# A change to a kernel

A Trainium2 kernel in raw Bass. Each change is traced through the code before it is run; then its result is given, and at the end why.

## The inputs

From the reference program:

~~~python
D_MODEL = 1024
BATCH = 1
SEQ = 256
DEPTH = 2
HEAD_DIM = 64
GROUP_W = D_MODEL // 4
MIX_W = 4 * GROUP_W
DIFF_HEADS = GROUP_W // HEAD_DIM
DIFF_QK_DIM = HEAD_DIM // 2
CONV_W = GROUP_W
CONV_KERNEL = 31
GMLP_HEADS = GROUP_W // HEAD_DIM
GMLP_W = GROUP_W
CHUNK = 128
FOX_HEADS = GROUP_W // HEAD_DIM
FOX_W = GROUP_W
D_FF = ((8 * D_MODEL // 3 + 127) // 128) * 128
Q_BLOCK = 128
N_MOD = 9
EPS = 1e-6
NEG_INF = -1e30
DIFF_Q0 = 0
DIFF_K0 = DIFF_Q0 + DIFF_HEADS * 2 * DIFF_QK_DIM
DIFF_V0 = DIFF_K0 + DIFF_HEADS * 2 * DIFF_QK_DIM
CONV0 = DIFF_V0 + DIFF_HEADS * HEAD_DIM
GMLP0 = CONV0 + 2 * CONV_W
FOX_Q0 = GMLP0 + 2 * GMLP_W
FOX_K0 = FOX_Q0 + FOX_W
FOX_V0 = FOX_K0 + FOX_W
FOX_F0 = FOX_V0 + FOX_W
IN_COLS = FOX_F0 + FOX_HEADS
HG_HEADS = 4
HG_DK = 128
HG_DV = 128
HG_WIDTH = HG_HEADS * HG_DK
HG_CHUNK = 64
AT_HEADS = 8
AT_KV_HEADS = 2
AT_HEAD_DIM = 64
AT_WIDTH = AT_HEADS * AT_HEAD_DIM
AT_KV_WIDTH = AT_KV_HEADS * AT_HEAD_DIM
WINDOW = 128
ATT_BLOCK = 128
def setup_inputs(seed=0):
    out = dict(first_inputs(seed))
    for name, value in second_inputs(seed + 1).items():
        if name != "x":
            out[name + "_2"] = value
    return out
def setup_inputs(seed=0):
    import zlib
    import numpy as np
    out = dict(_drawn_inputs(seed))
    spreads = {}
    factors = {'diff_qk_g': 5.321,
     'diff_out_g': 3.071,
     'conv_b': 4.621,
     'conv_norm_g': 3.65,
     'conv_norm_b': 8.0,
     'gmlp_norm_g': 7.01,
     'gmlp_norm_b': 8.0,
     'fox_qk_g': 8.0}
    for name, (base, spread) in spreads.items():
        noise = np.random.default_rng([zlib.crc32(name.encode()), seed]).standard_normal(out[name].shape)
        drawn = base * np.exp(spread * noise) if base else spread * noise
        out[name] = __import__('jax').numpy.asarray(drawn.astype(out[name].dtype))
    for name, factor in factors.items():
        out[name] = (out[name] * factor).astype(out[name].dtype)
    return out
~~~

## The kernel

This version passes the check below. Parts that the changes do not touch are left out, as marked.

~~~python
from contextlib import ExitStack
import concourse.bass as bass
from concourse import mybir
ALU = mybir.AluOpType
ACT = mybir.ActivationFunctionType
AX = mybir.AxisListType
F32 = mybir.dt.float32
F32R = mybir.dt.float32r
BF16 = mybir.dt.bfloat16
I32 = mybir.dt.int32
U8 = mybir.dt.uint8
P = 128
# ... lines 13 to 18 left out
PARTS = ("ffn", "mix", "ffn")
SUBS = 12
EVENTS = (4, 1)
class Steps:
    def __init__(self, eng, sem):
        self.eng, self.sem, self.k = eng, sem, 0
    def __call__(self, ins):
        ins.then_inc(self.sem, 1)
        self.k += 1
        self.eng.wait_ge(self.sem, self.k)
def program(nc, x, c, ada_w, ada_b, norm_g, ffn1_w_in, ffn1_w_out, ffn2_w_in, ffn2_w_out, w_in, w_out,
# ... lines 30 to 33 left out
    LAYERS, D, NADA = ada_w.shape
    S = x.shape[1]
    KC = D // P
    DFF = ffn1_w_out.shape[1]
    GROUPS = DFF // 256
    UNIT = 2048
    LOADED = 64
    CONVK = conv_w.shape[1]
    FFN_UNITS = 3 * GROUPS
    UNITS = {("ffn", 0): FFN_UNITS, ("ffn", 1): FFN_UNITS, ("mix", 0): 15, ("mix", 1): 27}
    NU = [sum(UNITS[(p, b)] for p in PARTS) for b in range(2)]
    assert all(n % 3 == 0 for n in NU) and S == 256 and D == 1024 and LAYERS == 2
    with ExitStack() as ctx:
# ... lines 47 to 50 left out
        whi = sb("whi", [P, 3, UNIT], F32R)
        wlo = sb("wlo", [P, 3, UNIT], F32R)
        xh = sb("xh", [P, KC, S], F32R)
        xl = sb("xl", [P, KC, S], F32R)
        hidh = sb("hidh", [P, 2, S], F32R)
        hidl = sb("hidl", [P, 2, S], F32R)
        sq8 = sb("sq8", [P, 2048])
        u8 = sb("u8", [P, 2048])
        gain = sb("gain", [P, D])
        shift = sb("shift", [P, D])
# ... lines 61 to 66 left out
        ident = sb("ident", [P, P])
# ... lines 68 to 78 left out
        condT = sb("condT", [P, 3, KC])
# ... lines 80 to 101 left out
        xs = u8[:, :].rearrange("p (a d) -> p a d", a=2)
        hid32 = u8[:, 0:512].rearrange("p (a f) -> p a f", a=2)
# ... lines 104 to 107 left out
        lasth, lastl = xh[:, 0:4, P:2 * P], xl[:, 0:4, P:2 * P]
# ... lines 109 to 158 left out
        ps = ctx.enter_context(nc.psum_tensor("ps", [P, 8, 512], F32))
        ACC, PVB, XT, HT, MB = 2, 5, 6, 6, 7
        def sem(name):
            return ctx.enter_context(nc.semaphore(name))
        raw_loaded = [sem(f"raw_loaded{i}") for i in range(3)]
        hi_done, lo_done, unit_used = sem("hi_done"), sem("lo_done"), sem("unit_used")
        x_loaded, c_loaded, out_stored = sem("x_loaded"), sem("c_loaded"), sem("out_stored")
        stage_loaded, smalls_loaded = sem("stage_loaded"), sem("smalls_loaded")
        ada0_loaded = [sem(f"ada0_loaded{i}") for i in range(3)]
        ada0_used = sem("ada0_used")
        adag_loaded, adag_used = sem("adag_loaded"), sem("adag_used")
        adam_loaded = [sem(f"adam_loaded{i}") for i in range(2)]
        adam_used = sem("adam_used")
        acc_zeroed, acc_init, accg_init = sem("acc_zeroed"), sem("acc_init"), sem("accg_init")
        mod_summed, mod_read = sem("mod_summed"), sem("mod_read")
        gate0_summed, gate0_read = sem("gate0_summed"), sem("gate0_read")
        gain_loaded, gate_loaded = sem("gain_loaded"), sem("gate_loaded")
        consts_ready, consts2_ready, dconsts_ready = sem("consts_ready"), sem("consts2_ready"), sem("dconsts_ready")
        stage_turned, prm_ready, cond_ready = sem("stage_turned"), sem("prm_ready"), sem("cond_ready")
        ws_turned = sem("ws_turned")
        dve_step, pe_step, act_step, pool_step = sem("dve_step"), sem("pe_step"), sem("act_step"), sem("pool_step")
        sp_waited, pool_waited, dve_waited = sem("sp_waited"), sem("pool_waited"), sem("dve_waited")
        act_setup = sem("act_setup")
        acc_done, h_ready, sq_ready, ysq_ready = sem("acc_done"), sem("h_ready"), sem("sq_ready"), sem("ysq_ready")
        xs_ready, xt_done, xh_ready, x_ready = sem("xs_ready"), sem("xt_done"), sem("xh_ready"), sem("x_ready")
# ... lines 184 to 189 stand in the diff
        mix_names = ("convsig", "conv_in", "conv_done", "foxqk_sq", "foxqk_r", "foxqk", "diffqk_sq", "diffqk",
                     "fx", "fl", "foxcum", "scores", "scores_read", "nmax", "probs", "pnorm", "pturned", "pt",
                     "pv", "outh", "o", "gu_sq", "gu_t", "gu_e", "gu", "lnv", "lny", "gv", "gmix", "dout_sq",
                     "gmixed", "cmean", "cvar_sq", "cexp", "cy", "dout", "craw",
                     "sq", "lam", "sigm", "silu", "hz", "hz1", "hz2", "hz3", "hz4", "ld", "le", "lx", "lmm", "sunk", "esink",
                     "hpv", "hsq", "gates", "branch", "mixed", "mixh", "hcum")
        s = {n: sem(n) for n in mix_names}
        def cols8(w, l, at, n=256):
            return w.rearrange("l (c p) n -> l p c n", p=P)[l, :, :, at:at + n]
        def half4(w, l, half, at):
            v = w.rearrange("l (h c p) n -> (l h) p c n", c=4, p=P)
            return v[2 * l + half:2 * l + half + 1, :, :, bass.ds(at, 256)].rearrange("l p c n -> p (l c) n")
# ... lines 202 to 210 left out
        def as4(t, j):
            return t[:, j, :].rearrange("p (c n) -> p c n", c=4)
        class Layer:
# ... lines 214 to 223 left out
            def ffn(self, j):
                return 2 * (2 * self.b + self.l) + j // 2
# ... lines 226 to 235 left out
        def acc_ready(eng, n, a):
            if a:
                eng.wait_ge(unit_used, LAST[n] + 4)
# ... lines 239 to 287 left out
        def _(sp):
# ... lines 289 to 291 left out
            for k in range(KC):
# ... lines 293 to 303 left out
            for L in layers():
                for kind, j, k0 in parts(L.b):
                    n, l = L.sub(j), L.l
                    m = n + 1 if n < 5 else 0
                    if kind == "ffn":
# ... lines 309 to 315 left out
                        def gu(k, half, at, i=0):
                            t = as4(raw, k % 3)
                            load(L, k, [(t[:, :, 0:256], half4(wg, l, half, at)),
                                        (t[:, :, 256:512], half4(wu, l, half, at + ug))], i)
                        def tile_of(two, odd, t):
# ... lines 321 to 323 left out
                            src = ada_chunks[bass.ds(2 * two + ((m // 3) * KC + odd), 1), :,
# ... lines 325 to 327 left out
                        def group(i, two=None, odd=0):
# ... lines 329 to 335 left out
                            load(L, k0 + 4, whole(as2, k0 + 4, rows2(wd, l, i, GROUPS)), i)
# ... lines 337 to 345 left out
                        if m:
                            group(0)
                            with sp.Fori(0, KC // 2) as two:
                                group(2 * two + 1, two, 0)
                                group(2 * two + 2, two, 1)
                            group(GROUPS - 2)
                        else:
                            with sp.Fori(0, GROUPS - 1) as i:
                                group(i)
                        load(L, k0 + FFN_UNITS - 1, whole(as2, k0 + FFN_UNITS - 1, rows2(wd, l, GROUPS - 1, GROUPS)))
                        continue
                    def tiles(i):
                        for q in (2 * i - 6, 2 * i - 5):
                            if 0 <= q < 24:
# ... lines 360 to 362 left out
                                sp.dma_start(adam[:, q % 2, :], ada_chunks[(m // 3) * KC + q // 3, :, at:at + 1024]
# ... lines 364 to 376 left out
                    else:
# ... lines 378 to 386 left out
                        for g in range(2):
                            load(L, k0 + 19 + g, whole(as4, k0 + 19 + g, cols4(w_branch_hgrn_2, l, 512 * g)))
                        for q in range(2):
                            k = k0 + 21 + q
                            v = w_branch_attn_2.rearrange("l (g c d) n -> l g d c n", g=2, c=4)
                            load(L, k, [(as4(raw, k % 3)[64 * g:64 * g + 64], v[l, g, :, :, 512 * q:512 * q + 512])
# ... lines 393 to 430 left out
        SUMS = (0, 4) + tuple(4 + 6 * i for i in range(1, 6))
        @block.tensor
        def _(pe):
            def mm3(o, wh, wl, ah, al, start, stop, **kw):
                pe.matmul(o, wh, al, start=start, stop=False, **kw)
                pe.matmul(o, wl, ah, start=False, stop=False, **kw)
                return pe.matmul(o, wh, ah, start=False, stop=stop, **kw)
            def tok3(o, ah, al, wh, wl, start=False, stop=False, **kw):
                pe.matmul(o, al, wh, start=start, stop=False, **kw)
                pe.matmul(o, ah, wl, start=False, stop=False, **kw)
                return pe.matmul(o, ah, wh, start=False, stop=stop, **kw)
            def split_ready(L, k, i=0):
                pe.wait_ge(lo_done, L.unit(k, i) + 4)
            st = Steps(pe, pe_step)
            pe.drain().then_inc(unit_used, 3)
            pe.wait_ge(consts_ready, 1)
            pe.wait_ge(stage_loaded, STAGES * 16)
            for t, n in enumerate(STAGE_ROWS):
                ins = pe.transpose(ps[:, 7, t * P:t * P + n], stage[0:n, t, :], ident[0:n, 0:n])
            ins.then_inc(stage_turned, 1)
            pe.wait_ge(smalls_loaded, SMALLS * 16)
            for i in range(8):
                ins = pe.transpose(ps[:, 4 + i // 4, (i % 4) * P:(i % 4) * P + P], wsn[:, i, :], ident[:, :])
# ... lines 454 to 456 left out
            pe.wait_ge(ada0_used, KC)
# ... lines 458 to 460 left out
            def modulation(m, q):
                if q == 0:
                    pe.wait_ge(adam_used, 24 * m + 2)
                pe.wait_ge(mod_read, SUMS[m] + q)
                pe.matmul(ps[:, sumb(m), :], ones_row[:, :], acc[:, 512 * q:512 * q + 512], start=True,
                          stop=True).then_inc(mod_summed, 1)
            def gate0(q):
                if q == 0:
                    pe.wait_ge(adag_used, KC + 1)
                    pe.wait_ge(mod_read, SUMS[1] + 6)
                else:
                    pe.wait_ge(gate0_read, q)
                pe.matmul(ps[:, MB, :], ones_row[:, :], accg[:, 512 * q:512 * q + 512], start=True,
                          stop=True).then_inc(gate0_summed, 1)
            def turn_x(n, a, f):
                pe.wait_ge(xs_ready, 4 * n + 2 * a + f + 1)
                if a:
                    pe.wait_ge(x_ready, 4 * n + f + 1)
                for q in range(4):
                    ins = pe.transpose(ps[:, XT + f, q * P:q * P + P],
# ... lines 481 to 497 stand in the diff
                        for a in range(2):
                            ins = pe.transpose(ps[:, HT, f * S + a * P:f * S + a * P + P],
                                               hid32[:, a, f * P:f * P + P], ident[:, :])
                    ins.then_inc(ht_done, 1)
                def down(k, a, fs=(0, 1), last=False):
                    wh, wl = as2(whi, k % 3), as2(wlo, k % 3)
                    t = slice(a * P, a * P + P)
# ... lines 505 to 529 stand in the diff
                    ki = 0 if isinstance(i, int) else i
                    between = sums or (lambda q: None)
                    split_ready(L, k + 2, ki)
                    pe.wait_ge(h32_ready, 2 * (g0 + g) + 1)
                    gate_up(k + 2, 0, 0)
                    between(0)
                    pe.wait_ge(h32_ready, 2 * (g0 + g) + 2)
                    gate_up(k + 2, 1, 0).then_inc(unit_used, 1)
                    between(1)
                    turn_hid(g)
                    split_ready(L, k + 3, ki)
                    gate_up(k + 3, 0, 1).then_inc(gu_ready, 1)
                    between(2)
# ... lines 543 to 549 stand in the diff
                    between(4)
                    down(k + 4, 1).then_inc(unit_used, 1)
                    between(5)
                with pe.Fori(0, GROUPS - 3) as i:
                    group(i, None, None)
                k = k0 + 3 * (GROUPS - 3)
# ... lines 556 to 568 stand in the diff
                if gates:
                    for b in range(3):
                        ins = pe.matmul(ps[:, 2 + b, :], zerow[:, 0:P], zerow[:, :], start=True, stop=True,
                                        skip_group_check=True)
                    st(ins)
                last = None
# ... lines 575 to 595 left out
            def turn(L, t, probs):
                pe.wait_ge(s["pnorm"], seq(L, TURNS, t + 1))
                for h in range(4):
                    for b in range(3):
                        ins = pe.transpose(turned[:, (3 * h + b) * P:(3 * h + b + 1) * P],
                                           probs[:, h, b * P:b * P + P], ident[:, :])
# ... lines 602 to 661 left out
            def mix(L, n, j, k0):
                for a in range(2):
                    for f in range(2):
                        turn_x(n, a, f)
                units = ZU2
                for i, (_, _, form) in enumerate(units):
                    k = k0 + i
                    split_ready(L, k)
                    if i >= 2:
                        pe.wait_ge(z_copied[L.b], L.l * NZ[L.b] + i - 1)
                    wh, wl = as8(whi, k % 3), as8(wlo, k % 3)
                    for f in range(1 if form == "F" else 2):
                        o = ps[:, i % 2, f * S:f * S + S]
                        natural = form == "N" or (form == "K" and f == 1)
                        if form == "K" and f == 1:
                            for a in range(2):
                                for kc in range(KC):
                                    ins = mm3(o[:, a * P:a * P + P], xh[:, kc, a * P:a * P + P],
                                              xl[:, kc, a * P:a * P + P], wh[:, kc, P:2 * P], wl[:, kc, P:2 * P],
                                              start=(kc == 0), stop=(kc == KC - 1))
                        elif natural:
                            for kc in range(KC):
                                ins = mm3(o, xh[:, kc, f * P:f * P + P], xl[:, kc, f * P:f * P + P],
                                          wh[:, kc, :], wl[:, kc, :], start=(kc == 0), stop=(kc == KC - 1))
                        else:
                            for kc in range(KC):
                                if i == 0 and f == 0 and kc % 4 == 0:
                                    pe.wait_ge(x_ready, 4 * n + 3 + kc // 4)
                                ins = mm3(o, wh[:, kc, f * P:f * P + P], wl[:, kc, f * P:f * P + P],
                                          xh[:, kc, :], xl[:, kc, :], start=(kc == 0), stop=(kc == KC - 1))
                    ins.then_inc(unit_used, 1)
# ... lines 693 to 697 left out
                for q in range(4):
                    k = at + q
                    split_ready(L, k)
# ... lines 701 to 704 left out
                    wh, wl = as4(whi, k % 3), as4(wlo, k % 3)
                    for r in range(4):
                        for kc in range(4):
                            x0 = 4 * (q // 2) + kc
                            ins = mm3(br_bank[q][:, r * S:r * S + S], wh[:, kc, r * P:r * P + P],
                                      wl[:, kc, r * P:r * P + P], xh[:, x0, :], xl[:, x0, :],
                                      start=(kc == 0), stop=(kc == 3))
                    ins.then_inc(unit_used, 1)
                pe.wait_ge(s["mixed"], 8 * L.l + 8)
                at += 4
                def project(u, a):
                    k = at + u
                    split_ready(L, k)
                    wh, wl = as2(whi, k % 3), as2(wlo, k % 3)
                    t = slice(a * P, a * P + P)
                    for f in range(2):
                        for b in range(2):
                            ins = tok3(ps[:, ACC + 2 * a + b, :], xh[:, 2 * u + f, t], xl[:, 2 * u + f, t],
                                       wh[:, f, 512 * b:512 * b + 512], wl[:, f, 512 * b:512 * b + 512],
# ... lines 724 to 726 left out
                project(0, 1).then_inc(unit_used, 1)
                project(1, 0)
                project(1, 1).then_inc(unit_used, 1)
                project(2, 0)
                project(3, 0).then_inc(acc_done, 1)
                project(2, 1).then_inc(unit_used, 1)
                project(3, 1).then_inc(unit_used, 1)
            def mix0(L, n, j, k0):
                l, m, at = L.l, n + 1, k0 + len(ZU1)
                def natural(i, a):
                    wh, wl = as8(whi, (k0 + i) % 3), as8(wlo, (k0 + i) % 3)
                    for kc in range(KC):
                        if i == 0 and kc % 4 == 0:
                            pe.wait_ge(x_ready, 4 * n + 2 * a + kc // 4 + 1)
# ... lines 741 to 743 left out
                def z(i):
# ... lines 745 to 747 left out
                    wh, wl = as8(whi, k % 3), as8(wlo, k % 3)
# ... lines 749 to 756 left out
                    ins.then_inc(unit_used, 1)
# ... lines 758 to 779 left out
                def project(e, a):
                    k, u = at + e, ORDER[e]
                    split_ready(L, k)
                    wh, wl = as2(whi, k % 3), as2(wlo, k % 3)
                    t = slice(a * P, a * P + P)
                    for f in range(2):
                        for b in range(2):
                            ins = tok3(ps[:, accb(n, a) + b, :], xh[:, 2 * u + f, t], xl[:, 2 * u + f, t],
                                       wh[:, f, 512 * b:512 * b + 512], wl[:, f, 512 * b:512 * b + 512],
                                       start=(e == 0 and f == 0), stop=(e == 3 and f == 1), skip_group_check=True)
                    return ins
                turn_x(n, 0, 0)
                turn_x(n, 0, 1)
                split_ready(L, k0)
                natural(0, 0)
                split_ready(L, k0 + 1)
                natural(1, 0)
                turn_x(n, 1, 0)
                turn_x(n, 1, 1)
                natural(0, 1).then_inc(unit_used, 1)
                natural(1, 1).then_inc(unit_used, 1)
# ... lines 801 to 848 left out
                project(0, 1).then_inc(unit_used, 1)
                modulation(m, 1)
                project(1, 1).then_inc(unit_used, 1)
# ... lines 852 to 855 left out
                project(2, 1).then_inc(unit_used, 1)
# ... lines 857 to 860 left out
                project(3, 1).then_inc(unit_used, 1)
            for L in layers():
                for kind, j, k0 in parts(L.b):
                    (ffn if kind == "ffn" else mix if L.b else mix0)(L, L.sub(j), j, k0)
        @block.scalar
        def _(act):
# ... lines 867 to 881 left out
            def hi(L, k, i=0):
                act.wait_ge(raw_loaded[k % 3], LOADED * L.turn(k, i) + LOADED)
                act.wait_ge(unit_used, L.unit(k, i) + 1)
                if L.b == 0 and unit_form(L, k) == "F":
                    act.activation(as8(whi, k % 3)[:, :, 0:4], as8(raw, k % 3)[:, :, 0:4],
                                   ACT.Copy).then_inc(hi_done, 1)
                else:
                    act.activation(whi[:, k % 3, :], raw[:, k % 3, :], ACT.Copy).then_inc(hi_done, 1)
            def used(L, k, i=0):
                act.wait_ge(unit_used, L.unit(k, i) + 4)
# ... lines 892 to 904 left out
            def upper_x(n, a, f):
                act.wait_ge(xt_done, 4 * n + 2 * a + f + 1)
                act.activation(xh[:, 4 * f:4 * f + 4, a * P:a * P + P],
                               ps[:, XT + f, :].rearrange("p (c t) -> p c t", c=4), ACT.Copy).then_inc(xh_ready, 1)
# ... lines 909 to 930 left out
            def first():
# ... lines 932 to 940 left out
                for q in range(2):
                    act.wait_ge(mod_summed, q + 1)
                    act.activation(shift[:, 512 * q:512 * q + 512], ps[:, q, :], ACT.Copy).then_inc(mod_read, 1)
# ... lines 944 to 947 left out
            def summed(m, q):
                act.wait_ge(mod_summed, SUMS[m] + q + 1)
                if q < 2:
                    act.activation(shift[:, 512 * q:512 * q + 512], ps[:, sumb(m), :], ACT.Copy).then_inc(mod_read, 1)
                else:
                    act.activation(gate[:, m % 2, 512 * (q - 4):512 * (q - 4) + 512], ps[:, sumb(m), :], ACT.Copy,
                                   scale=1.0 if m % 3 == 1 else 0.5).then_inc(mod_read, 1)
            def gate0(q):
                act.wait_ge(gate0_summed, q + 1)
# ... lines 957 to 963 stand in the diff
                    else:
# ... lines 965 to 977 stand in the diff
                hi(L, k0 + 3)
                with act.Fori(0, GROUPS - 3) as i:
                    hi(L, k0 + 4, i)
                    upper(i)
                    hi(L, k0 + 5, i)
# ... lines 983 to 985 left out
                g = GROUPS - 3
# ... lines 987 to 991 left out
                upper(g)
# ... lines 993 to 999 left out
                hi(L, k + 7)
                if n == 0:
                    gate0(0)
                    gate0(1)
                upper(g + 1)
# ... lines 1005 to 1013 stand in the diff
                act.activation(y, y, ACT.Exp, scale=-0.5).then_inc(y_ready, 1)
            def copied(L, i):
                act.wait_ge(z_copied[L.b], L.l * NZ[L.b] + i + 1)
            def softmax(L, a, tile, sink=False):
                act.wait_ge(s["nmax"], seq(L, ROUNDS, a + 1))
# ... lines 1019 to 1026 left out
            def turned_out(L, t):
# ... lines 1028 to 1030 left out
                act.activation(PT1, turned, ACT.Copy).then_inc(s["pt"], 1)
            def xo(a, b):
                return xh[:, a:b, :].rearrange("p c t -> p (c t)")
            def stage2(L, st, k0, name):
# ... lines 1035 to 1061 left out
                elif name == "hlast":
                    act.wait_ge(s["hpv"], l + 1)
                    act.activation(HF[:, :, :].rearrange("p h t -> p (h t)"), stat2,
                                   ACT.Copy).then_inc(s["hsq"], 1)
# ... lines 1066 to 1074 left out
                elif name == "hout":
                    used(L, k0 + len(ZU2) - 1)
                    act.wait_ge(s["silu"], 2 * l + 2)
                    act.activation(xh[:, 0:4, :], HF[:, :, :], ACT.Copy).then_inc(s["outh"], 1)
                elif name == "attout":
                    act.wait_ge(s["pv"], seq(L, TURNS, 2))
                    act.activation(xh[:, 4:8, :].rearrange("p c t -> p (c t)"), stat2,
                                   ACT.Copy).then_inc(s["outh"], 1)
# ... lines 1083 to 1086 left out
            def mix(L, n, j, k0):
                if n == 7:
                    act.wait_ge(consts2_ready, 1)
                for i in range(27):
                    if i + 2 <= 27:
                        hi(L, k0 + i + 2)
                    if i < len(ZU2):
# ... lines 1094 to 1097 left out
                        act.activation(dst, src, ACT.Copy).then_inc(z_copied[1], 1)
                    for name in PLAN2.get(i, []):
                        stage2(L, st, k0, name)
                    if i == 22:
                        used(L, k0 + 22)
                        for q in range(KC):
                            act.wait_ge(s["branch"], 2 * L.l + 1 + q // 4)
                            act.activation(xh[:, q, :], u8[:, q * S:q * S + S], ACT.Copy).then_inc(s["mixh"], 1)
            def mix0(L, n, j, k0):
                l, m = L.l, n + 1
                def copy(i, func=ACT.Copy):
# ... lines 1109 to 1161 left out
                act.activation(xo(4, 6), zt["gu"], ACT.Copy).then_inc(s["outh"], 1)
# ... lines 1163 to 1168 left out
                act.activation(xo(0, 2), s0f[:, 1024:1536], ACT.Copy).then_inc(s["outh"], 1)
# ... lines 1170 to 1179 left out
                act.activation(xo(6, 8), ps[:, PVB, :], ACT.Copy).then_inc(s["outh"], 1)
# ... lines 1181 to 1186 left out
                act.activation(xo(2, 4), zt["ca"], ACT.Copy).then_inc(s["outh"], 1)
# ... lines 1188 to 1190 left out
            first()
            for L in layers():
                for kind, j, k0 in parts(L.b):
# ... lines 1194 to 1196 left out
                    (ffn if kind == "ffn" else mix if L.b else mix0)(L, n, j, k0)
            boundary(SUBS, None, 0)
        @block.vector
        def _(dve):
            tt, ts, stt = dve.tensor_tensor, dve.tensor_scalar, dve.scalar_tensor_tensor
# ... lines 1202 to 1217 left out
            def root(w, low, high, eps):
                m, y, t = w[:, 0:1], w[:, 1:2], w[:, 2:3]
                st(stt(m, low, eps, high, ALU.add, ALU.add))
                ts(y.bitcast(I32), m.bitcast(I32), -0.5, MAGIC, ALU.mult, ALU.add)
                st(ts(w[:, 3:4], m, -0.5, None, ALU.mult))
                for _ in range(3):
                    st(stt(t, y, y, w[:, 3:4], ALU.mult, ALU.mult))
                    st(stt(y, t, 1.5, y, ALU.add, ALU.mult))
# ... lines 1226 to 1235 left out
            for n in range(1, 8):
                b = 1 << (n - 1)
                st(ts(ge, xf, float(b), None, ALU.is_ge))
                st(stt(hmask[:, n, :], xf, float(2 * b), ge, ALU.is_lt, ALU.mult))
# ... lines 1240 to 1243 left out
            def ada_first(ks):
                for k in ks:
# ... lines 1246 to 1250 left out
                    stt(acc[:, 0:2048], adaf[:, k % 3], condT[:, 2, k:k + 1], acc[:, 0:2048], ALU.mult,
                        ALU.add).then_inc(ada0_used, 1)
# ... lines 1253 to 1263 left out
            dve.tensor_reduce(lamb[:, 0:4], lprod[:, :, :], AX.X, ALU.add).then_inc(s["lam"], 1)
            dve.wait_ge(act_setup, 2)
            for l in range(LAYERS):
                st(tt(lamb[:, 8 + l:9 + l], lamb[:, 4 + 2 * l:5 + 2 * l], lamb[:, 5 + 2 * l:6 + 2 * l], ALU.subtract))
                st(ts(lamb[:, 8 + l:9 + l], lamb[:, 8 + l:9 + l], LAM_INIT[l], None, ALU.add))
# ... lines 1269 to 1272 left out
            st(tt(lbt[:, 0, :], b0, lbt[:, 4, :], ALU.subtract))
            tt(lbt[:, 1, :], b1, lbt[:, 4, :], ALU.subtract).then_inc(s["lam"], 1)
            dve.wait_ge(act_setup, 3)
            tt(lbt[:, 4, :], lbt[:, 2, :], lbt[:, 3, :], ALU.add).then_inc(s["lam"], 1)
            dve.wait_ge(act_setup, 4)
            tt(la[:, 1, :], lbt[:, 1, :], lbt[:, 5, :], ALU.subtract)
            tt(l1[:, 1, :], lbt[:, 0, :], lbt[:, 5, :], ALU.subtract).then_inc(dconsts_ready, 1)
# ... lines 1280 to 1283 left out
            tt(sel[0:4, :, :], ident[0:4, 0:4].unsqueeze(2).to_broadcast([4, 4, P]),
               ident[0:4, 0:4].unsqueeze(2).to_broadcast([4, 4, P]), ALU.mult)
            ada_first(range(4, KC))
            dve.wait_ge(ada0_used, KC)
            dve.drain().then_inc(adam_used, 2)
            dve.drain().then_inc(adag_used, 1)
            def lo(L, k, i=0):
                dve.wait_ge(hi_done, L.unit(k, i) + 1)
                if L.b == 0 and unit_form(L, k) == "F":
                    a = [as8(t, k % 3)[:, :, 0:4] for t in (wlo, raw, whi)]
                else:
                    a = [t[:, k % 3, :] for t in (wlo, raw, whi)]
                tt(a[0], a[1], a[2].bitcast(F32), ALU.subtract).then_inc(lo_done, 1)
            def used(L, k, i=0):
                dve.wait_ge(unit_used, L.unit(k, i) + 4)
            def newton(st, e, ms, y, t, r):
                dve.wait_ge(y_ready, e + 1)
                st(tt(t, y, y, ALU.mult))
                st(stt(t, ms, EPS, t, ALU.add, ALU.mult))
                st(ts(t, t, -0.5, 1.5, ALU.mult, ALU.add))
                st(tt(r, y, t, ALU.mult))
            def residual(n, a, f):
# ... lines 1306 to 1310 left out
                tt(d, d, rtmp[:, f, :], ALU.add).then_inc(h_ready, 1)
# ... lines 1312 to 1319 left out
            def post_residual(n, a, f, y):
                d = h[:, a, 512 * f:512 * f + 512]
                stt(d, rtmp[:, f, :], y, d, ALU.mult, ALU.add).then_inc(h_ready, 1)
# ... lines 1323 to 1326 left out
                else:
                    post_scaled(n, a, 0)
                    post_scaled(n, a, 1)
                    y = post_root(n, a)
                    post_residual(n, a, 0, y)
                    post_residual(n, a, 1, y)
# ... lines 1333 to 1345 stand in the diff
            def lower_x(n, a, f):
                dve.wait_ge(xh_ready, 4 * n + 2 * a + f + 1)
                d = xh[:, 4 * f:4 * f + 4, a * P:a * P + P]
                tt(xl[:, 4 * f:4 * f + 4, a * P:a * P + P], ps[:, XT + f, :].rearrange("p (c t) -> p c t", c=4),
                   d.bitcast(F32), ALU.subtract).then_inc(x_ready, 1)
            def boundary(n, L, k0):
                finish(n - 1, 0)
# ... lines 1353 to 1369 stand in the diff
                lower_x(n, 1, 0)
                lower_x(n, 1, 1)
            def summed(m, q):
                dve.wait_ge(mod_summed, SUMS[m] + q + 1)
                if q == 2:
                    dve.wait_ge(gain_loaded, 16 * (m + 1))
                c = slice(512 * (q - 2), 512 * (q - 2) + 512)
                stt(gain[:, c], ps[:, sumb(m) if m else q, :], 1.0, gain[:, c], ALU.add, ALU.mult).then_inc(mod_read, 1)
            def first():
                L = layers()[0]
                lo(L, 0)
# ... lines 1381 to 1388 stand in the diff
                for a in range(2):
                    for f in range(2):
                        lower_x(0, a, f)
            def ada(m, q, two=0):
                at, k = q % 2, 2 * two + q // 3
                dve.wait_ge(adam_loaded[at], (16 * (12 * (m - 1) + q // 2 + 1)) + 48 * two)
# ... lines 1395 to 1397 left out
                seg = acc[:, 1024 * (q % 3):1024 * (q % 3) + 1024]
                scalar = condT[:, 2, bass.ds(k, 1)]
                stt(seg, adam[:, at, :], scalar, seg, ALU.mult, ALU.add).then_inc(adam_used, 1)
            def ada_gate(k):
                dve.wait_ge(adag_loaded, 16 * k + 16)
                dve.wait_ge(accg_init, 16)
# ... lines 1404 to 1423 stand in the diff
                lo(L, k0 + 3)
                def group(i, two=None, odd=0):
                    tiles = m and two is not None
                    lo(L, k0 + 4, i)
                    if tiles:
                        ada(m, 3 * odd, two)
                    lower(i)
# ... lines 1431 to 1440 left out
                if m:
                    with dve.Fori(0, KC // 2) as two:
                        group(2 * two, two, 0)
                        group(2 * two + 1, two, 1)
                else:
                    with dve.Fori(0, GROUPS - 3) as i:
                        group(i)
                g = GROUPS - 3
                k = k0 + 3 * g
                lo(L, k + 4)
                lower(g)
# ... lines 1452 to 1456 left out
                if m:
                    summed(m, 3)
                lo(L, k + 6)
                lo(L, k + 7)
                lower(g + 1)
# ... lines 1462 to 1470 stand in the diff
                dve.wait_ge(z_copied[L.b], L.l * NZ[L.b] + i + 1)
            def logits(L, st, a, tile, mask, scale, g=None):
                dve.wait_ge(s["scores"], seq(L, ROUNDS, a + 1))
                stt(tile[:, :, 0:P], sc0, scale, mask[:, 0:P].unsqueeze(1).to_broadcast([P, 4, P]), ALU.mult, ALU.add)
                stt(tile[:, :, P:3 * P], sc1, scale, mask[:, P:3 * P].unsqueeze(1).to_broadcast([P, 4, 2 * P]),
                    ALU.mult, ALU.add).then_inc(s["scores_read"], 1)
                dve.wait_ge(s["scores_read"], seq(L, ROUNDS, a + 1))
                if g is not None:
                    for h in range(4):
                        ins = stt(tile[:, h, :], dist[:, :], -(2.0 ** -(4 * g + h + 1)), tile[:, h, :], ALU.mult, ALU.add)
# ... lines 1481 to 1483 left out
                if g is not None:
# ... lines 1485 to 1487 left out
                    tt(sinke[:, :].rearrange("p (b h) -> p b h", b=2), sk, m2, ALU.subtract)
                ts(nmx[:, :], mx[:, :], -1.0, None, ALU.mult).then_inc(s["nmax"], 1)
            def sums_of(L, st, a, g=None):
                dve.wait_ge(s["probs"], seq(L, ROUNDS, a + 1))
                if g is not None:
                    st(tt(ssum[:, :], ssum[:, :], sinke[:, :], ALU.add))
# ... lines 1494 to 1498 left out
            def rest_out(L, n, c0, c1, src):
                dve.wait_ge(s["outh"], seq(L, OUTS, n))
                tt(xl[:, c0:c1, :].rearrange("p c t -> p (c t)"), src,
                   xh[:, c0:c1, :].bitcast(F32).rearrange("p c t -> p (c t)"), ALU.subtract).then_inc(s["o"], 1)
# ... lines 1503 to 1511 left out
            def stage2(L, st, k0, name):
# ... lines 1513 to 1516 left out
                elif name == "hprep":
# ... lines 1518 to 1521 left out
                    st(stt(u8h[1], flat(HF), 0.0, u8h[0], ALU.min, ALU.subtract))
                    tt(u8h[0], u8h[1], flat(HF), ALU.subtract).then_inc(s["hz1"], 1)
                    dve.wait_ge(s["hz1"], l + 1)
                    dve.wait_ge(s["silu"], 2 * l + 1)
                    for h in range(4):
                        seg = slice(h * S, h * S + S)
                        ts(HF[:, h, :], u8h[1][:, seg], lbc[:, 1, h:h + 1], lbc[:, 0, h:h + 1], ALU.add, ALU.max)
                        ins = ts(sq8h[0][:, seg], u8h[1][:, seg], lbc[:, 1, h:h + 1], lbc[:, 0, h:h + 1], ALU.add,
                                 ALU.subtract)
# ... lines 1531 to 1533 left out
                    st(tt(flat(HF), flat(HF), sq8h[0], ALU.add))
                    for b in range(8):
                        seg = slice((b % 2) * P, (b % 2) * P + P)
                        ins = dve.tensor_tensor_scan(HC[:, b // 2, seg], ones_row[:, :], HF[:, b // 2, seg], 0.0,
                                                     ALU.mult, ALU.add)
# ... lines 1539 to 1543 left out
                elif name.startswith("lev"):
# ... lines 1545 to 1555 left out
                    tt(e[:, :, 0:w], hc[:, :, 0:w], hc[:, :, b - 1:b].to_broadcast([P, cnt, w]),
                       ALU.subtract).then_inc(s["ld"], 1)
# ... lines 1558 to 1574 left out
                elif name == "hnorm":
                    flat = HF[:, :, :].rearrange("p h t -> p (h t)")
                    newton(st, L.event(0), stat2, sq8h[1], u8h[0], u8h[1])
                    st(stt(flat, flat, prm[:, HGN + l:HGN + l + 1], u8h[1], ALU.mult, ALU.mult))
# ... lines 1579 to 1583 left out
            def branch(L, st, k0, n):
# ... lines 1585 to 1589 left out
                else:
                    st(tt(sq8h[n % 2], br_bank[n], gate, ALU.mult))
                    tt(u8h[n % 2], u8h[n % 2], sq8h[n % 2], ALU.add).then_inc(s["branch"], 1)
            def mix(L, n, j, k0):
# ... lines 1594 to 1596 left out
                for i in range(27):
# ... lines 1598 to 1603 left out
                    if i == 22:
                        for q in range(KC):
                            dve.wait_ge(s["mixh"], 8 * L.l + q + 1)
                            tt(xl[:, q, :], u8[:, q * S:q * S + S], xh[:, q, :].bitcast(F32),
                               ALU.subtract).then_inc(s["mixed"], 1)
            def mix0(L, n, j, k0):
                l, m = L.l, n + 1
                ca2 = zt["ca"].rearrange("p (c t) -> p c t", c=2)
                def tiles(first, last):
                    for q in range(first, last):
                        ada(m, q)
                def gelu_in(nth, z, tmp):
                    dve.wait_ge(s["gu_sq"], 2 * l + nth)
                    st(ts(tmp, tmp, GELU_A, 1.0, ALU.mult, ALU.add))
                    tt(tmp, tmp, z, ALU.mult).then_inc(s["gu_t"], 1)
                def head_norm(e, y, gains, names, done):
                    newton(st, L.event(e), stat2, y, u8h[1], u8h[0])
                    for i, name in enumerate(names):
                        ins = stt(zt[name], zt[name], gains[:, 2 * l + i:2 * l + i + 1], u8[:, 512 * i:512 * i + 512],
# ... lines 1623 to 1641 left out
                mm, y, tmp, half = (lnr[:, i, :] for i in range(4))
# ... lines 1643 to 1653 left out
                tt(v, v, ngb[:, 1, l:l + 1, :].to_broadcast([P, 2, 256]), ALU.add).then_inc(s["gv"], 1)
# ... lines 1655 to 1658 left out
                ts(f, f, fb[0:4, l:l + 1], None, ALU.add).then_inc(s["fx"], 1)
# ... lines 1660 to 1700 left out
                tt(s0f, s0f, s1f, ALU.subtract).then_inc(s["pnorm"], 1)
# ... lines 1702 to 1726 left out
                stt(ca2, mean, -4.0, ca2, ALU.mult, ALU.add).then_inc(s["craw"], 1)
# ... lines 1728 to 1750 left out
        def _(pool):
# ... lines 1752 to 1773 left out
            def start_sums(n):
                m = n + 1
                pool.wait_ge(mod_summed, SUMS[m])
# ... lines 1777 to 1790 left out
            def diagonals(l):
                for d in range(TAPS):
# ... lines 1793 to 1796 left out
                    pool.tensor_scalar(diag[d % RING], ident[:, :], w, 0.0, ALU.mult, ALU.add).then_inc(diag_ready, 1)
# ... lines 1798 to 1837 left out
~~~

## The check

Each version is built for the chip and then run in the instruction-level simulator with its race detector on. The run must end, and the outputs must be finite and agree with the reference within bounds. A version can fail by a data race, a semaphore race, a deadlock, NaN or inf, wrong values, a read of memory that it has not written, or a refusal by the build. The simulator fills memory that was never written with NaN and refuses most reads of bytes that still belong to an earlier tile.

## Change 1, to the kernel above

~~~diff
--- before.py
+++ after.py
@@ -184,6 +184,7 @@
         gu_ready, sig_ready = sem("gu_ready"), sem("sig_ready")
         prod_ready, h32_ready = sem("prod_ready"), sem("h32_ready")
         ht_done, hidh_ready, hid_ready = sem("ht_done"), sem("hidh_ready"), sem("hid_ready")
+        tail_turned, tail_hidh, tail_hid = sem("tail_turned"), sem("tail_hidh"), sem("tail_hid")
         diag_ready, diag_used = sem("diag_ready"), sem("diag_used")
         ms_ready, y_ready = sem("ms_ready"), sem("y_ready")
         z_copied = [sem("z_copied0"), sem("z_copied1")]
@@ -481,17 +482,33 @@
                                        xs[:, a, 512 * f + q * P:512 * f + q * P + P], ident[:, :])
                 ins.then_inc(xt_done, 1)
             def ffn(L, n, j, k0):
-                g0, m = L.ffn(j) * GROUPS, (n + 1 if n < 5 else 0)
-                def gate_up(k, a, half, first=False):
+                g0, h0, m = L.ffn(j) * GROUPS, L.ffn(j) * (GROUPS - 1), (n + 1 if n < 5 else 0)
+                def gate_up(k, a, half):
                     wh, wl = as4(whi, k % 3), as4(wlo, k % 3)
                     t = slice(a * P, a * P + P)
-                    if first:
-                        pe.wait_ge(x_ready, 4 * n + 2 * a + half + 1)
                     for q in range(4):
                         kc = 4 * half + q
                         ins = tok3(ps[:, a, :], xh[:, kc, t], xl[:, kc, t], wh[:, q, :], wl[:, q, :],
                                    start=(kc == 0), stop=(kc == KC - 1))
                     return ins
+                def gate_up_first(k, a, half, part):
+                    wh, wl = as4(whi, k % 3), as4(wlo, k % 3)
+                    t = slice(a * P, a * P + P)
+                    pe.wait_ge((xh_ready, x_ready)[part], 4 * n + 2 * a + half + 1)
+                    for q in range(4):
+                        kc = 4 * half + q
+                        if part == 0:
+                            pe.matmul(ps[:, a, :], xh[:, kc, t], wl[:, q, :], start=(kc == 0), stop=False)
+                            ins = pe.matmul(ps[:, a, :], xh[:, kc, t], wh[:, q, :], start=False, stop=False)
+                        else:
+                            ins = pe.matmul(ps[:, a, :], xl[:, kc, t], wh[:, q, :], start=False, stop=(kc == KC - 1))
+                    return ins
+                def turn_last(a):
+                    pe.wait_ge(h32_ready, 2 * (g0 + GROUPS - 1) + a + 1)
+                    for f in range(2):
+                        ins = pe.transpose(ps[:, HT, a * S + f * P:a * S + f * P + P],
+                                           hid32[:, a, f * P:f * P + P], ident[:, :])
+                    ins.then_inc(tail_turned, 1)
                 def turn_hid(g):
                     pe.wait_ge(h32_ready, 2 * (g0 + g) + 2)
                     for f in range(2):
@@ -505,25 +522,29 @@
                     for f in fs:
                         ah, al = hidh[:, f, t], hidl[:, f, t]
                         if last:
-                            ah, al = lasth[:, 2 * f + a, :], lastl[:, 2 * f + a, :]
+                            ah, al = lasth[:, 2 * a + f, :], lastl[:, 2 * a + f, :]
                         for b in range(2):
                             ins = tok3(ps[:, ACC + 2 * a + b, :], ah, al,
                                        wh[:, f, 512 * b:512 * b + 512], wl[:, f, 512 * b:512 * b + 512],
                                        skip_group_check=True)
                     return ins
                 turn_x(n, 0, 0)
+                split_ready(L, k0)
+                gate_up_first(k0, 0, 0, 0)
                 turn_x(n, 0, 1)
-                split_ready(L, k0)
-                gate_up(k0, 0, 0, True)
+                gate_up_first(k0, 0, 0, 1)
+                split_ready(L, k0 + 1)
+                gate_up_first(k0 + 1, 0, 1, 0)
+                gate_up_first(k0 + 1, 0, 1, 1).then_inc(gu_ready, 1)
                 turn_x(n, 1, 0)
-                split_ready(L, k0 + 1)
-                gate_up(k0 + 1, 0, 1, True).then_inc(gu_ready, 1)
-                turn_x(n, 1, 1)
                 for b in range(4):
                     pe.matmul(ps[:, ACC + b, :], zerow[:, 0:P], zerow[:, :], start=True, stop=True,
                               skip_group_check=True)
-                gate_up(k0, 1, 0, True).then_inc(unit_used, 1)
-                gate_up(k0 + 1, 1, 1, True).then_inc(unit_used, 1)
+                gate_up_first(k0, 1, 0, 0)
+                turn_x(n, 1, 1)
+                gate_up_first(k0, 1, 0, 1).then_inc(unit_used, 1)
+                gate_up_first(k0 + 1, 1, 1, 0)
+                gate_up_first(k0 + 1, 1, 1, 1).then_inc(unit_used, 1)
                 def group(i, k, g, sums=None, last=False):
                     if not isinstance(i, int):
                         k, g = k0, i
@@ -543,7 +564,7 @@
                     gate_up(k + 3, 1, 1).then_inc(unit_used, 1)
                     between(3)
                     split_ready(L, k + 4, ki)
-                    pe.wait_ge(hid_ready, g0 + g + 1)
+                    pe.wait_ge(hid_ready, h0 + g + 1)
                     if last:
                         return
                     down(k + 4, 0)
@@ -556,13 +577,15 @@
                 group(0, k, GROUPS - 3, (lambda q: modulation(m, q)) if m else None)
                 group(0, k + 3, GROUPS - 2, (lambda q: gate0(q) if q < 2 else None) if n == 0 else None, True)
                 k += 7
-                down(k, 0)
-                turn_hid(GROUPS - 1)
-                down(k, 1, (0,))
+                down(k, 0, (0,))
+                turn_last(0)
+                down(k, 0, (1,))
+                turn_last(1)
                 split_ready(L, k + 1)
-                pe.wait_ge(hid_ready, g0 + GROUPS)
+                pe.wait_ge(tail_hid, 2 * L.ffn(j) + 1)
                 down(k + 1, 0, last=True).then_inc(acc_done, 1)
-                down(k, 1, (1,)).then_inc(unit_used, 1)
+                down(k, 1).then_inc(unit_used, 1)
+                pe.wait_ge(tail_hid, 2 * L.ffn(j) + 2)
                 down(k + 1, 1, last=True).then_inc(unit_used, 1)
             def scores(L, st, q, k, base, width, gates=False):
                 out_of = [lambda h: sc0[:, h, :], lambda h: sc1[:, h, :]]
@@ -957,7 +980,7 @@
                 act.activation(gate[:, 0, 512 * q:512 * q + 512], ps[:, MB, :], ACT.Copy,
                                scale=0.5).then_inc(gate0_read, 1)
             def ffn(L, n, j, k0):
-                g0, m = L.ffn(j) * GROUPS, (n + 1 if n < 5 else 0)
+                g0, h0, m = L.ffn(j) * GROUPS, L.ffn(j) * (GROUPS - 1), (n + 1 if n < 5 else 0)
                 def sigmoid(g, a, k=0, i=0):
                     if a:
                         act.wait_ge(unit_used, L.unit(k, i) + 4)
@@ -965,13 +988,14 @@
                         act.wait_ge(gu_ready, g0 + g + 1)
                     act.activation(sig[:, a, :], ps[:, a, 0:256], ACT.Sigmoid).then_inc(sig_ready, 1)
                 def upper(g):
-                    act.wait_ge(ht_done, g0 + g + 1)
-                    if isinstance(g, int) and g == GROUPS - 1:
-                        act.activation(lasth, ps[:, HT, :].rearrange("p (c t) -> p c t", c=4),
-                                       ACT.Copy).then_inc(hidh_ready, 1)
-                    else:
-                        act.activation(hidh[:, :, :].rearrange("p f t -> p (f t)"), ps[:, HT, :],
-                                       ACT.Copy).then_inc(hidh_ready, 1)
+                    act.wait_ge(ht_done, h0 + g + 1)
+                    act.activation(hidh[:, :, :].rearrange("p f t -> p (f t)"), ps[:, HT, :],
+                                   ACT.Copy).then_inc(hidh_ready, 1)
+                def upper_last(a):
+                    act.wait_ge(tail_turned, 2 * L.ffn(j) + a + 1)
+                    act.activation(lasth[:, 2 * a:2 * a + 2, :],
+                                   ps[:, HT, a * S:a * S + S].rearrange("p (c t) -> p c t", c=2),
+                                   ACT.Copy).then_inc(tail_hidh, 1)
                 hi(L, k0 + 2)
                 sigmoid(0, 0)
                 sigmoid(0, 1, k0 + 1)
@@ -1005,9 +1029,10 @@
                 hi(L, k + 8)
                 sigmoid(g + 2, 0)
                 sigmoid(g + 2, 1, k + 6)
+                upper_last(0)
                 if n < SUBS - 1:
                     hi(L, k + 9)
-                upper(g + 2)
+                upper_last(1)
             def rs(st, e, y, ms):
                 act.wait_ge(ms_ready, e + 1)
                 st(act.activation(y, ms, ACT.Ln, bias=epsc[:, 0:1]))
@@ -1333,13 +1358,17 @@
             def norm_root(n, a):
                 dve.wait_ge(sq_ready, 4 * n + 2 * a + 2)
                 root(rstat[:, a, :], ssq[:, 2 * a:2 * a + 1], ssq[:, 2 * a + 1:2 * a + 2], EPS)
+            def gained(n, a, f):
+                c = slice(512 * f, 512 * f + 512)
+                return tt(xs[:, a, c], h[:, a, c], gain[:, c], ALU.mult)
             def scale_x(n, a, f):
                 o = xs[:, a, 512 * f:512 * f + 512]
                 c = slice(512 * f, 512 * f + 512)
                 r = rstat[:, a, 1:2]
                 if n < 6:
-                    st(stt(o, h[:, a, c], r, gain[:, c], ALU.mult, ALU.mult))
-                    tt(o, o, shift[:, c], ALU.add).then_inc(xs_ready, 1)
+                    if f:
+                        st(gained(n, a, f))
+                    stt(o, o, r, shift[:, c], ALU.mult, ALU.add).then_inc(xs_ready, 1)
                 else:
                     dve.wait_ge(gain_loaded, 16 * (n + 1))
                     stt(o, h[:, a, c], r, gain[:, c], ALU.mult, ALU.mult).then_inc(xs_ready, 1)
@@ -1353,17 +1382,20 @@
                 if n == SUBS:
                     finish(n - 1, 1)
                     return
-                norm_root(n, 0)
                 if n < 6:
                     dve.wait_ge(mod_read, SUMS[n] + 6)
+                    gained(n, 0, 0)
                 else:
                     dve.wait_ge(gate_loaded, 16 * (n - 5))
+                norm_root(n, 0)
                 scale_x(n, 0, 0)
                 scale_x(n, 0, 1)
                 lower_x(n, 0, 0)
                 lower_x(n, 0, 1)
                 finish(n - 1, 1)
                 lo(L, k0 + 1)
+                if n < 6:
+                    gained(n, 1, 0)
                 norm_root(n, 1)
                 scale_x(n, 1, 0)
                 scale_x(n, 1, 1)
@@ -1381,8 +1413,10 @@
                 summed(0, 2)
                 summed(0, 3)
                 dve.wait_ge(mod_read, 4)
+                st(gained(0, 0, 0))
                 scale_x(0, 0, 0)
                 scale_x(0, 0, 1)
+                st(gained(0, 1, 0))
                 scale_x(0, 1, 0)
                 scale_x(0, 1, 1)
                 lo(L, 1)
@@ -1404,20 +1438,21 @@
                 dve.wait_ge(adag_used, k + 1)
                 stt(accg, adag, condT[:, 2, bass.ds(k, 1)], accg, ALU.mult, ALU.add).then_inc(adag_used, 1)
             def ffn(L, n, j, k0):
-                g0, m = L.ffn(j) * GROUPS, (n + 1 if n < 5 else 0)
+                g0, h0, m = L.ffn(j) * GROUPS, L.ffn(j) * (GROUPS - 1), (n + 1 if n < 5 else 0)
                 def product(g, a):
                     dve.wait_ge(sig_ready, 2 * (g0 + g) + (a + 1))
                     tt(prod[:, a, :], ps[:, a, 0:256], sig[:, a, :], ALU.mult).then_inc(prod_ready, 1)
                     dve.wait_ge(prod_ready, 2 * (g0 + g) + (a + 1))
                     tt(hid32[:, a, :], prod[:, a, :], ps[:, a, 256:512], ALU.mult).then_inc(h32_ready, 1)
                 def lower(g):
-                    dve.wait_ge(hidh_ready, g0 + g + 1)
-                    if isinstance(g, int) and g == GROUPS - 1:
-                        tt(lastl, ps[:, HT, :].rearrange("p (c t) -> p c t", c=4), lasth.bitcast(F32),
-                           ALU.subtract).then_inc(hid_ready, 1)
-                    else:
-                        tt(hidl[:, :, :].rearrange("p f t -> p (f t)"), ps[:, HT, :],
-                           hidh[:, :, :].bitcast(F32).rearrange("p f t -> p (f t)"), ALU.subtract).then_inc(hid_ready, 1)
+                    dve.wait_ge(hidh_ready, h0 + g + 1)
+                    tt(hidl[:, :, :].rearrange("p f t -> p (f t)"), ps[:, HT, :],
+                       hidh[:, :, :].bitcast(F32).rearrange("p f t -> p (f t)"), ALU.subtract).then_inc(hid_ready, 1)
+                def lower_last(a):
+                    dve.wait_ge(tail_hidh, 2 * L.ffn(j) + a + 1)
+                    c = slice(2 * a, 2 * a + 2)
+                    tt(lastl[:, c, :], ps[:, HT, a * S:a * S + S].rearrange("p (c t) -> p c t", c=2),
+                       lasth[:, c, :].bitcast(F32), ALU.subtract).then_inc(tail_hid, 1)
                 lo(L, k0 + 2)
                 product(0, 0)
                 product(0, 1)
@@ -1462,9 +1497,10 @@
                 lo(L, k + 8)
                 product(g + 2, 0)
                 product(g + 2, 1)
-                lower(g + 2)
+                lower_last(0)
                 if n < SUBS - 1:
                     lo(L, k + 9)
+                lower_last(1)
                 if n == 0:
                     dve.wait_ge(gate0_read, 2)
             def copied(L, i):
~~~

### Trace

1. Hunks in order.
   - Three semaphores are added: `tail_turned`, `tail_hidh`, `tail_hid`.
   - PE: `gate_up_first` splits the first gate/up product into an `xh` part and an `xl` part (banks 0 and 1). `turn_last(a)` writes bank 6, columns 256a to 256a+255.
   - PE: `down` indexes `lasth` by `2*a+f`. The opening and the zeroing of banks 2–5 are reordered. `hid_ready` is counted from `h0`. The tail is split by `a`.
   - ACT: `upper` counts from `h0`; `upper_last(a)` is new, and `hi(L, k + 9)` stands between its two halves.
   - DVE: `gained`, a new `scale_x` and a new boundary order; `first` uses `st(gained(...))`.
   - DVE: `lower` counts from `h0`; `lower_last(a)` is new, with `lo(L, k + 9)` between the halves.

2. Do the counts meet? `turn_hid` now runs for groups 0 to GROUPS-2, which is GROUPS-1 increments of `ht_done` per ffn, and `h0 = L.ffn(j) * (GROUPS - 1)`. The first ffn waits 1 to GROUPS-1 and the second starts at GROUPS. `gu_ready` and `h32_ready` still count GROUPS groups from `g0`. The tail semaphores get two increments per ffn, each from one engine, and the waits are `2*ffn+1` and `2*ffn+2`. Consistent.

3. Accumulation in the opening. Bank 0 gets `start` at kc=0 in part 0 of unit k0. Half 0's `xl` part follows, then both parts of half 1, with `stop` at kc=7 in part 1. Bank 1 runs the same way. All three products per kc are present: xh·wl, xh·wh, xl·wh. The transposes between them go to banks 6 and 7 and the zero matmuls to banks 2–5, so no `start` clears bits in banks 0 or 1. The `lasth` layout also agrees: the transpose column a·256+f·128 is chunk 2a+f, which `down` reads.

4. Can the opening deadlock? PE now needs `lo_done` of k0 before `turn_x(n, 0, 1)`. After an ffn, `lo(L, k + 9)` is that unit (k0 + 3·GROUPS), issued by DVE before the boundary. In `first`, `lo(L, 0)` comes first. After the b=1 mix, ACT's `i + 2 <= 27` covers unit 27; the tail of mix0 is left out. PE also needs `lo_done` of k0+1 before `turn_x(n, 1, 0)`. On DVE `lo(L, k0 + 1)` already stands before the `scale_x(n, 1, 0)` which that transpose awaits, so nothing circular is added. In `first`, `lo(L, 1)` precedes the `lower_x` loop, which supplies the `x_ready` values.

5. Does zeroing banks 2–5 earlier overwrite the previous sub's result? It follows `turn_x(n, 1, 0)`, which waits `xs_ready` 4n+3. That increment is in `scale_x(n, 1, 0)`, after `finish(n - 1, 1)` and after `norm_root(n, 1)`, whose `sq_ready` wait is 4n+4. The readers are behind it.

6. `gained` before the root. Does it read `h` before its write lands? The Trainium skill states that a same-engine read after write on VectorE needs a semaphore or an intervening op. `gained(n, 0, 0)` touches only f=0, and f=1's residual follows that write in `finish`; its first lines are left out. So no failure is shown here. Its output is consumed only after the `st` waits inside `root`, and f=1 uses `st(gained(...))`. Algebraically (h·gain)·r + shift is unchanged. The region `u8[:, 0:512]` also holds `hid32`: PE's `turn_last` calls precede the `acc_done` that a finished sub signals. Where ACT's squares dump their output is left out.

7. `lasth` overlays `xh[:, 0:4, P:2P]`. Its last reader as x is `gate_up` of unit k+5 with a=1, issued before `turn_last(0)`; matmuls complete in program order, so `tail_turned` covers it. `hi(L, k + 9)` needs unit k+6 used, which is signalled before the tail, so the interleaving on ACT does not block. PE's `tail_hid` waits are reached after both transposes have been issued.

8. PSUM bank 6 in the tail. One bank is 512 fp32 columns, so the two halves of `HT` share a bank and all four quadrants. PE runs:
   `turn_last(0)`, `down(k, 0, (1,))`, `turn_last(1)`.
   The only wait in `turn_last(1)` is `pe.wait_ge(h32_ready, 2 * (g0 + GROUPS - 1) + a + 1)`, with a=1. Which reader of half 0 does this order? `h32_ready` comes from `product(g + 2, 1)` on DVE, and the next DVE instruction in program order is `lower_last(0)`, the bank 6 read itself. That increment therefore fires before the read.

9. The ACT side: `product(g + 2, 1)` awaits `sigmoid(g + 2, 1, k + 6)`, which ACT issues before `upper_last(0)`. So the wait does not order ACT's read of columns 0–255 either. PE waits for `tail_hid` only after `turn_last(1)`, and `turn_last` contains no wait on `tail_hidh`. The matmuls of `down(k, 0, (1,))` separate the two transposes by time only.

10. Is it harmless because the columns are disjoint? The Trainium skill's PSUM page says that a TensorE write beside a ScalarE or VectorE read of one bank and quadrant collides even at disjoint columns, and that guarding is by bank × quadrant. Both accesses cover 128 partitions. A second pair exists: `upper_last(1)` on ACT waits only `tail_turned`, so it may read bank 6 while DVE is in `lower_last(0)`; reads against reads collide too.

11. Contrast with the removed form: `turn_hid(GROUPS - 1)` waited for both products and filled the bank before `ht_done`; ACT read it whole, and DVE followed on `hidh_ready`. `turn_x` likewise keeps `pe.wait_ge(x_ready, 4 * n + f + 1)` before rewriting its bank. The new tail has no counterpart.

12. Weighing. Counts, accumulation, layout and opening waits close on printed lines. The fault found is bank 6: `turn_last(1)` is unordered with `upper_last(0)` and `lower_last(0)`, in the first ffn already. The bytes are disjoint, so values stay right if the accesses miss each other in time or if only byte overlap counts; that is the main road to a pass. The forecast is a PSUM bank conflict reported as a data race.

Verdict before the run: it fails with a data race (chance of passing: 36 in 100).

### Result

The version failed with a data race.

~~~text
PsumBankConflict: PSUM bank conflict (core 0): Activation READ(ps) and the earlier PE WRITE(ps) both use PSUM bank 6, partitions 0-31, and nothing orders them: the earlier instruction is PE instruction #842 and engine Activation is only synchronized with PE instructions through #834.
Prior Instruction I-1727 :  PE Matmult out=[dt.float32@ps_set+3456:[[4096, 128], [1, 128]]] in=[dt.float32@ident_set:[[128, 128], [1, 128]], dt.float32@u8_set+384:[[2048, 128], [1, 128]]] start_tensor_calc=True stop_tensor_calc=True is_transpose=True tile_size=(128, 128) tile_position=(0, 0)  update:S[tail_turned]++1
Current Instruction I-9418 : ACT Activation wait:S[tail_turned]>=1 out=[dt.float32r@xh_set+128:[[2048, 128], [256, 2], [1, 128]]] in=[dt.float32@ps_set+3072:[[4096, 128], [1, 256]], 0, 1, 0] func=ActivationFunctionType.Copy  update:S[tail_hidh]++1
~~~

## Trying a fix

Steps 8 and 9 found this. I-1727, PE #842, is the second transpose of `turn_last(1)` (3456 = bank 6, column 384); I-9418 is `upper_last(0)` reading from 3072. ACT's #834 ends `turn_last(0)`; six `down` matmuls and two transposes reach #842.

~~~diff
--- before.py
+++ after.py
@@ -581,7 +581,7 @@
                 turn_last(0)
                 down(k, 0, (1,))
+                pe.wait_ge(tail_hid, 2 * L.ffn(j) + 1)
                 turn_last(1)
                 split_ready(L, k + 1)
-                pe.wait_ge(tail_hid, 2 * L.ffn(j) + 1)
                 down(k + 1, 0, last=True).then_inc(acc_done, 1)
                 down(k, 1).then_inc(unit_used, 1)
~~~

Moving the existing wait puts `turn_last(1)` behind `lower_last(0)` and, through `tail_hidh`, behind `upper_last(0)`. `upper_last(1)` then follows `lower_last(0)` too, which closes step 10's second pair. Neither first half needs `turn_last(1)`, so no cycle appears and counts stay. The remaining risk is a later fault that the first hid, chiefly `gained` reading `h` or overwriting `xs` beside left-out lines; that seems the smaller risk. Chance of passing: 83 in 100.

The patched version passed the check.

The run confirms that the check accepts the moved wait and that no second fault showed behind the first; the patched version was not run on a chip. The patch cures the fault, since bank 6 is read before it is rewritten. It gives up the overlap of the second half's transposes with the first half's reads. Putting `turn_last(1)` after `split_ready(L, k + 1)` and that wait would order the accesses equally (not run).

## Why change 1 failed

The rule is that two engines which use one PSUM bank in the same quadrant of 32 partitions must be ordered, whichever columns they touch. Before the change the bank was filled whole, and the wait on `hid_ready` came after both reads. A chip would be harmed whenever the accesses coincide: the Trainium skill's PSUM page measures `PSUM_COLLISION` and wrong reads even at disjoint columns (this kernel on a chip: not run).

The trace in hindsight. The forecast was right. Step 8 decided it by asking which reader `h32_ready` orders, and step 9 showed that ACT's read is not ordered either. The result settles step 12's doubt whether only byte overlap counts: the check goes by bank and partitions. Step 10's second pair, `upper_last(1)` against `lower_last(0)`, is not named by the message (not run alone). Steps 4 and 6 rested partly on left-out lines, the tail of mix0 and the squares' output, and said so; step 12 then overstates in saying that the opening waits close on printed lines, since the one after mix0 does not, nor does the one after the b=1 mix: its printed lines show ACT's `hi` of unit 27 but not DVE's `lo`. The patched version keeps the new opening and `gained`, and it passed.

To carry over. When one PSUM transfer is split into halves that different engines write and read in turn, check that each later write into the bank waits for the earlier half's readers and that no two engines read the bank unordered, or that the halves lie in different banks or quadrants; disjoint columns do not help.
